# A change to a kernel

A Trainium2 kernel in Tile for eight cores. Each change is traced through the code before it is run; then its result is given, and at the end why.

## The inputs

From the reference program:

~~~python
D_MODEL = 2048
BATCH = 1
SEQ = 256
DEPTH = 2
CTX_LEN = 256
GRID_W = 64
EPS = 1e-6
SHORT_CONV = 3
A_DK = 128
A_DV = 128
A_HEADS = D_MODEL // 128
A_QK = A_HEADS * A_DK
A_WIDTH = A_HEADS * A_DV
DN_CHUNK = 64
B_WIDTH = D_MODEL
C_WIDTH = D_MODEL
C_GROUPS = D_MODEL // 128
C_CHUNK = 128
D_WIDTH = D_MODEL
D_GROUPS = 4
D_GW = D_WIDTH // D_GROUPS
POOL_RADII = (1, 2, 4, 8)
N_EVEN = (DEPTH + 1) // 2
N_ODD = DEPTH // 2
QKV_W = 2 * A_QK + A_WIDTH
EVEN_SPLITS = (QKV_W, QKV_W + A_WIDTH, QKV_W + A_WIDTH + 4 * A_HEADS,
               QKV_W + A_WIDTH + 4 * A_HEADS + B_WIDTH,
               QKV_W + A_WIDTH + 4 * A_HEADS + 2 * B_WIDTH,
               QKV_W + A_WIDTH + 4 * A_HEADS + 3 * B_WIDTH)
EVEN_COLS = QKV_W + A_WIDTH + 4 * A_HEADS + 4 * B_WIDTH
ODD_SPLITS = (2 * C_WIDTH, 3 * C_WIDTH, 3 * C_WIDTH + D_WIDTH)
ODD_COLS = 3 * C_WIDTH + 2 * D_WIDTH
kernel_name = 'hybrid_deltanet_shortconv_chunkmlp_pool_prefix_dit'
~~~

The reference program's inputs, by name, type and shape, before any split over the cores:

~~~text
x: bfloat16 [1, 256, 2048]
c: bfloat16 [1, 2048]
ctx: bfloat16 [1, 256, 2048]
c_ctx: bfloat16 [2048]
ada_w: bfloat16 [2, 2048, 6144]
ada_b: bfloat16 [2, 6144]
norm_w: bfloat16 [2, 2048]
e_w_in: bfloat16 [1, 2048, 16448]
e_conv_qkv: bfloat16 [1, 3, 6144]
e_a_log: bfloat16 [1, 2, 16]
e_dt_bias: bfloat16 [1, 2, 16]
e_head_norm: bfloat16 [1, 128]
e_conv_b: bfloat16 [1, 3, 2048]
e_w_out: bfloat16 [1, 4096, 2048]
o_w_in: bfloat16 [1, 2048, 10240]
o_ln_w: bfloat16 [1, 2048]
o_ln_b: bfloat16 [1, 2048]
o_w_s: bfloat16 [1, 16, 128, 128]
o_b_s: bfloat16 [1, 16, 128]
o_pool_w: bfloat16 [1, 4, 512, 512]
o_pool_scale: bfloat16 [1, 2048]
o_w_out: bfloat16 [1, 4096, 2048]
final_norm_w: bfloat16 [2048]
~~~

## The kernel

This version passes the check below. Parts that the changes do not touch are left out, as marked.

~~~python
import numpy as np
import ml_dtypes
import concourse.bass as bass
from concourse import mybir
BF = mybir.dt.bfloat16
F32 = mybir.dt.float32
ALU = mybir.AluOpType
ACT = mybir.ActivationFunctionType
AX = mybir.AxisListType
EPS = 1e-6
G8 = [list(range(8))]
RADII = (1, 2, 4, 8)
def dbg(*a):
    pass
# ... lines 15 to 32 left out
    same = half[:, None] == half[None, :]
# ... lines 34 to 54 left out
def kernel(tc, ins, outs):
    nc = tc.nc
    elog = {"V": [], "A": [], "P": []}
    elog_on = [False]
# ... lines 59 to 69 left out
    V, A, P, T = Logged(nc.vector, "V"), Logged(nc.scalar, "A"), Logged(nc.gpsimd, "P"), nc.tensor
    import contextlib
    es = contextlib.ExitStack()
    with es:
        sb = es.enter_context(tc.tile_pool(name="sb", bufs=1))
# ... lines 75 to 78 left out
        def tl(shape, dt, name, tag=None, bufs=1, pool=None):
            return (pool or cur[0]).tile(shape, dt, name=name, tag=tag or name, bufs=bufs)
        SLOT = {"ada0_0": 0, "ada0_1": 1, "w_k": 3, "w_v": 4, "w_q": 5, "ada0_2": 6, "ada1_0": 7, "ada1_1": 0, "ada1_2": 1, "w_cg": 2,
                "w_hb": 3, "w_bg": 4, "w_zb": 5, "w_za": 6, "wo01": 7, "wo00": 0, "w_vo": 1, "w_po0": 2, "w_po1": 3, "w_zd": 4, "w_uo": 5,
                "w_zc": 6, "wo11": 7, "wo10": 0}
        def w8(name, ncol=256):
            return sb.tile([128, 16, ncol], BF, name=name, tag="W8_%d" % SLOT[name])
        def ps(tag="m", bufs=5, dt=F32):
            n = 512 if dt == F32 else 1024
            return pp.tile([128, n], dt, name="ps_" + tag, tag="ps_" + tag, bufs=bufs)
        def w(shape, dt, tag, bufs=2):
            return cur[0].tile(shape, dt, name=tag, tag=tag, bufs=bufs)
        lab = [""]
        pl = {}
# ... lines 93 to 95 left out
        def mm(*a, **k):
            return rec(T.matmul(*a, **k))
# ... lines 98 to 108 left out
        def after(a, b, sync=True):
            cls = mybir.DependencyClass.Sync if sync else mybir.DependencyClass.NoSync
            tc.add_manual_dep(a.ins, b.ins.name, mybir.DependencyInfo(cls, mybir.DependencyReason.DATA), reason="load order")
# ... lines 112 to 128 left out
        for k_ in names:
# ... lines 130 to 151 left out
        def load_x(i):
            src = ins["x"][0] if i < 2 else ins["ctx"][0]
# ... lines 154 to 159 left out
        def C(name):
            o, ww = off[name]
            return cb[:, o:o + ww]
        def CF(name):
            o, ww = off[name]
            return cf[:, o:o + ww]
# ... lines 166 to 190 left out
        W = {}
        def load_w(name, src, coff, ncol=256, pieces=2):
            t_ = w8("w_" + name) if ncol == 256 else tl([128, 16, ncol], BF, "w_" + name)
# ... lines 194 to 197 left out
        def transpose_rows(src, name, pool=None):
# ... lines 199 to 215 left out
        v0 = transpose_rows(vr0, "v0", sb)
        def mod_g(out, wt, hh, ncol):
            for k in range(16):
                mm(out, lhsT=wt[:, k, hh * 128:hh * 128 + 128], rhs=cT[:, :, 0:ncol, k], start=(k == 0), stop=(k == 15))
                if k % 8 == 7:
                    yield
        pay0 = tl([128, 2, 4], F32, "pay0", pool=sb)
        pm = ps("m")
# ... lines 224 to 232 left out
        mods = tl([128, 8, 8], F32, "mods", pool=sb)
        with tc.collective(replica_groups=G8, shared_outs=[mods[:]], sems=1) as cc:
            inc = cc.remote_dma_broadcast_einops(mods[:], pay0[:].rearrange("p a b -> p (a b)"), remote_sem=cc.sems[0], repeat="R p f -> S p R f")
            cc.wait_inc(cc.sems[0], inc, acquire=[mods[:]])
        wab = tl([128, 16, 64], BF, "w_ab")
        after(load_x(3), payi)
        after(dma(out=wab[:], in_=win[:, :, 8192:8256]), payi)
# ... lines 240 to 249 left out
        for hf in (0, 1):
# ... lines 251 to 259 left out
        x32 = tl([64, 2048], F32, "x32")
# ... lines 261 to 299 left out
        lab[0] = "x32"
# ... lines 301 to 310 left out
        for k in range(16):
            if k % 8 == 0:
                lab[0] = "hT%d" % (k // 8)
                h_cols(range(k // 8 * 3, k // 8 * 3 + 3))
                if k == 0:
                    lab[0] = "v1"
                    v1 = transpose_rows(vr1, "v1", sb)
# ... lines 318 to 322 left out
        def gather(src, shape, dt, name, tag=None, bufs=1, pool=None):
            g = (pool or sb).tile([128, 8] + shape, dt, name=name, tag=tag or name, bufs=bufs)
            nd = "abc"[:len(shape)]
            pat = "R p %s -> S p R %s" % (" ".join(nd), " ".join(nd))
            with tc.collective(replica_groups=G8, shared_outs=[g[:]], sems=1) as cc:
                inc_ = cc.remote_dma_broadcast_einops(g[:], src, remote_sem=cc.sems[0], repeat=pat)
                cc.wait_inc(cc.sems[0], inc_, acquire=[g[:]])
            return g
# ... lines 331 to 337 left out
        lab[0] = "hT2"
        h_cols(range(6, 16))
        lab[0] = "pc"
        pc = ps("m")
# ... lines 342 to 352 left out
        lab[0] = ""
# ... lines 354 to 357 left out
        def inproj(wt, cols, ntok, tag="acc", bufs=2):
            p_ = ps(tag, bufs)
            m_ = cols.stop - cols.start
            for k in range(16):
                mm(p_[0:m_, 0:ntok], lhsT=wt[:, k, cols], rhs=hT[k][:, 0:ntok], start=(k == 0), stop=(k == 15))
                if k % 4 == 3:
                    yield
            return p_
        def run(g):
            try:
                while True:
                    next(g)
            except StopIteration as e_:
                return e_.value
        def conv3(src, ntok, taps, tag, eng=V):
            acc = w([128, ntok], F32, tag)
            A.activation(acc[:], src[:, 0:ntok], ACT.Copy, scale=taps[1])
            segs = [(0, 4, 64)] + ([(256, 1, 256)] if ntok == 512 else [])
            for o_, r_, l_ in segs:
                sv = src[:, o_:o_ + r_ * l_].rearrange("p (r l) -> p r l", r=r_)
                av = acc[:, o_:o_ + r_ * l_].rearrange("p (r l) -> p r l", r=r_)
                vrec.append(eng.scalar_tensor_tensor(av[:, :, 1:], sv[:, :, :-1], taps[0], av[:, :, 1:], ALU.mult, ALU.add))
                eng.scalar_tensor_tensor(av[:, :, :-1], sv[:, :, 1:], taps[2], av[:, :, :-1], ALU.mult, ALU.add)
            return acc
        def conv3p(src, ntok, taps, tag, slot):
            acc = tl([128, ntok], F32, tag, slot)
# ... lines 384 to 394 left out
        def silu2(out, src, ntok, tag):
            t_ = w([128, ntok], F32, tag, 1)
            A.activation(t_[:], src, ACT.Tanh, scale=0.5)
            vrec.append(V.scalar_tensor_tensor(out, t_[:], 1.0, src, ALU.add, ALU.mult))
        def taps3(idx, h):
            return [v1[:, jt * 6 + idx * 2 + h:jt * 6 + idx * 2 + h + 1] for jt in range(3)]
        def project(nm, idx, h, ntok):
            p_ = yield from inproj(W[nm], slice(h * 128, h * 128 + 128), ntok)
            acc = conv3(p_, ntok, taps3(idx, h), "cacc%d" % ntok)
            s2 = tl([128, ntok], BF, "s2%s%d" % (nm, h))
            silu2(s2[:], acc[:], ntok, "cth%d" % ntok)
            return s2
        def inv_norm(srcs, ntok, scale, name):
            nt = ntok // 128
            pq = ps("m")
            rn = tl([128, 2, nt], F32, name)
            for h in (0, 1):
                sq = w([128, ntok], BF, "sq%d" % ntok, 1)
                A.activation(sq[:], srcs[h][:], ACT.Square)
                for t in range(nt):
                    mm(pq[:, h * nt + t:h * nt + t + 1], lhsT=sq[:, t * 128:t * 128 + 128], rhs=C("ones")[:, 0:1], start=True, stop=True)
                V.tensor_scalar(rn[:, h, :], pq[:, h * nt:h * nt + nt], scale, 4 * EPS * scale, ALU.mult, ALU.add)
# ... lines 417 to 420 left out
        def chunk(n, d):
            s, m = n // 4, n % 4
            c_ = m if d == 0 else 3 - m
            return BASE[s] + 64 * c_, c_, c_ % 2
        HS = (slice(0, 64), slice(64, 128))
        MSEL = (slice(0, 4, 3), slice(1, 3))
        ab = tl([64, 2, 8, 32], F32, "ab", "dg", 2)
        for s in (0, 1):
            P.tensor_copy(ab[:, s], AB[0:64, :, s * 32:s * 32 + 32])
        ab = ab[:].rearrange("p s r t -> p (s r t)")
        first = len(bulkq)
# ... lines 432 to 441 stand in the diff
            return t_
        ada02 = w8("ada0_2")
        bulk(out=ada02[:], in_=ada_v[0][:, :, bass.ds(own + 4096, 256)])
        ada1 = []
        for t in range(3):
            ada1.append(w8("ada1_%d" % t))
            bulk(out=ada1[t][:], in_=ada_v[1][:, :, bass.ds(own + 2048 * t, 256)])
        for nm in ("cg", "hb", "bg", "zb", "za"):
            load_w(nm, win, bass.ds(own + offs[nm], 256))
        wo0 = load_wo(ins["e_w_out"][0], "wo0")
        xo = tl([128, 2, 256], BF, "xo", pool=sb)
# ... lines 453 to 455 left out
        dma(out=rct[:], in_=rcd[bass.ds(pid, 1), :].to_broadcast([128, 256]))
        load_w("vo", owin, bass.ds(own + 2048, 256))
        pg0 = pid - pid % 2
        load_w("po0", owin, bass.ds(pg0 * 256 + 6144, 256))
        load_w("po1", owin, bass.ds(pg0 * 256 + 6400, 256))
# ... lines 461 to 463 left out
        pw_ = tl([128, 4, 256], BF, "pw_", pool=sb)
        pwflat = ins["o_pool_w"][0].rearrange("g (k p) c -> p g k c", p=128)
        dma(out=pw_[:], in_=pwflat[:, bass.ds(pid // 2, 1), :, bass.ds((pid % 2) * 256, 256)].rearrange("p g k c -> p (g k) c"))
        ws = tl([128, 2, 128], BF, "ws", pool=sb)
        dma(out=ws[:], in_=ins["o_w_s"][0].rearrange("g p q -> p g q"))
        bs = tl([1, 256], BF, "bs", pool=sb)
        dma(out=bs[:], in_=ins["o_b_s"][0:1].rearrange("a g q -> a (g q)"))
        lnb = tl([1, 256], BF, "lnb", pool=sb)
# ... lines 472 to 474 left out
        lab[0] = "py"
        py = ps("m")
        pyv = py[:, 0:32].rearrange("p (n c) -> p n c", n=8)
        for n_ in range(8):
            for d in (0, 1):
                t0, _, hf = chunk(n_, d)
# ... lines 481 to 502 left out
        lv = ll[:].rearrange("p (u v c) -> p v u c", v=2, c=4)
        V.tensor_tensor(gbc[:], lv[:, :, :, 0:2], ncoef[:, :, 0:2].unsqueeze(2).to_broadcast([128, 2, 4, 2]), ALU.mult)
        gb = tl([128, 8, 4], F32, "gb")
        V.scalar_tensor_tensor(gb[:].rearrange("p (u v) c -> p u v c", v=2), ll[:].rearrange("p (u v c) -> p u v c", v=2, c=4), -1.0,
                               coef[:].unsqueeze(1).to_broadcast([128, 4, 2, 4]), ALU.mult, ALU.mult)
        dbg("gb", gb[:])
        dbg("yv", yv[:])
        lab[0] = "pgt"
        pgt = ps("m")
        for par in (0, 1):
            mm(pgt[0:8, par * 128:par * 128 + 128], lhsT=gbc[:, par].rearrange("p a b -> p (a b)"), rhs=CF("ident"), start=True, stop=True)
        pgs = pgt[0:8, 0:256].rearrange("p (a b) -> p a b", a=4)
# ... lines 515 to 523 left out
        V.tensor_tensor(X[:, :, 16:].rearrange("p a (b c) -> p a b c", c=16), X[:, :, 16:].rearrange("p a (b c) -> p a b c", c=16),
                        bo[:].rearrange("p (a b) -> p a b", a=4)[:, :, 0:3].unsqueeze(3).to_broadcast([8, 4, 3, 16]), ALU.add)
# ... lines 526 to 528 left out
        xoi = V.tensor_copy(Xo[:, 0, 1:3, :], X[:, 1:3, ::-1])
        V.tensor_tensor(Xo[:, 1], tot.to_broadcast([8, 4, 64]), Xo[:, 0], ALU.subtract)
        totd = tl([8, 4, 8], F32, "totd")
        P.tensor_tensor(totd[:], CF("ident")[0:8, 0:8].unsqueeze(1).to_broadcast([8, 4, 8]), tot.to_broadcast([8, 4, 8]), ALU.mult)
        lab[0] = "pg0"
        pg = ps("m")
        pgv = pg[:, 0:64].rearrange("p (q n h) -> p q n h", q=4, n=8)
        for par in (0, 1):
            for qi in (0, 1):
                if qi == 0:
# ... lines 539 to 546 stand in the diff
            o = tl([128, 8, 64], dt, name, tag, 2)
            eng.tensor_tensor(o[:], CF("id64").unsqueeze(1).to_broadcast([128, 8, 64]), cols8(ap), ALU.mult)
            return o
        def v8(ap):
            return ap[:].rearrange("p (a b) -> p a b", a=8)
# ... lines 552 to 569 stand in the diff
        for st_ in (0, 1):
            n0 = st_ * 4
            lab[0] = "pG%d" % st_
            pG = ps("m")
            pGs.append(pG)
            pGv = pG[:].rearrange("p (m h i) -> p m h i", m=4, h=2)
            for m in range(4):
                for h in (0, 1):
# ... lines 578 to 598 stand in the diff
            dgbs.append(diag(sc_[:, 3, n0:n0 + 4, :], BF, "dgb%d" % st_, "dgb", P if st_ else V))
            N = tl([128, 8, 64], BF, "N%d" % st_)
            V.tensor_tensor(N[:], v8(pGs[st_]), cols8(rkp[:, n0:n0 + 4, :]), ALU.mult)
# ... lines 602 to 608 stand in the diff
        for st_ in (0, 1):
            lab[0] = "pB%d" % st_
            pB = ps("m")
            mm(pB[:], lhsT=C("bones"), rhs=dgbs[st_][:].rearrange("p a b -> p (a b)"), start=True, stop=True)
            V.tensor_tensor(GB[st_][:], v8(pB), GB[st_][:], ALU.mult)
        for st_ in (0, 1):
            V.tensor_tensor(GB[st_][:], GB[st_][:], Es[st_][:], ALU.mult)
        Ns = GB
        lab[0] = "init"
        NL = [{}, {}]
# ... lines 619 to 624 stand in the diff
        for s in (0, 1):
            level_mask(1, s, V)
        for s in (0, 1):
            level_mask(4, s, P)
        for s in (0, 1):
            rt = w([128, 8, 2, 64], BF, "RT%d" % s)
            V.tensor_tensor(rt[:, :, 0, :], NL[s][1][:], idb, ALU.add)
            level_mask(2, s, V)
            pU = ps("m")
            for pr in range(8):
                for hs in HS:
                    mm(pU[hs, pr * 64:pr * 64 + 64], lhsT=NL[s][1][hs, pr, :], rhs=C("id64")[hs, :], start=True, stop=True)
            V.tensor_tensor(rt[:, :, 1, :], v8(pU), idb, ALU.add)
            RT[s] = rt
        def tok_major(src, pt):
            for t in range(4):
                for h in (0, 1):
                    tr(pt[:, t * 256 + h * 128:t * 256 + h * 128 + 128], src[h][:, t * 128:t * 128 + 128], C("ident"))
        rqp = tl([128, 4, 2], F32, "rqp")
        mcol = tl([128, 8], F32, "mcol", pool=sb)
        qT, tm, vT = [], [], []
        egl = tl([128, 8, 2, 2], F32, "egl")
        egc = tl([128, 4, 2], F32, "egc")
        dgqs = []
        def half_silu(acc, ntok, tag):
            t_ = w([128, ntok], F32, tag, 1)
            A.activation(t_[:], acc[:], ACT.Tanh, scale=0.5)
            return t_
        def silu_end(acc, t_, ntok, name, out):
            s2 = tl([128, ntok], BF, name)
            V.scalar_tensor_tensor(s2[:], t_[:], 1.0, acc[:], ALU.add, ALU.mult)
            out.append(s2)
        def conv_x(p_, h):
            taps = taps3(0, h)
            acc = w([128, 256], F32, "cacc256")
# ... lines 660 to 667 left out
        def fillers():
# ... lines 669 to 715 left out
            pq = ps("m")
# ... lines 717 to 727 left out
            kts = tl([128, 8, 128], BF, "kts")
            vts = tl([128, 8, 128], BF, "vts")
            AT = tl([128, 4, 2, 2, 64], BF, "AT")
# ... lines 731 to 737 left out
            pg = ps("m")
            for par in (0, 1):
                mm(pg[:, 0:16].rearrange("p (n h) -> p n h", h=2)[:, par::2, :], lhsT=Xo[:, 1, 2 * par:2 * par + 2, :].rearrange("p a b -> p (a b)"), rhs=CF("ident")[0:8, 0:8], start=True, stop=True)
            mm(pg[:, 16:48], lhsT=onesf[0:8, :], rhs=totd[:].rearrange("p a b -> p (a b)"), start=True, stop=True)
            yield
            sb0 = tl([128, 8, 2], F32, "sb0")
            V.tensor_tensor(sb0[:], gg[:, 0], gb[:, :, 2:4], ALU.add)
            A.activation(sc_[:, 1].rearrange("p n h -> p (n h)"), pg[:, 0:16], ACT.Exp)
            egh = tl([128, 2, 2, 4, 2], F32, "egh")
            A.activation(egh[:].rearrange("p v q u h -> p (v q u h)"), pg[:, 16:48], ACT.Exp)
            A.activation(sc_[:, 0], sb0[:], ACT.Exp)
            A.activation(egc[:], gg[:, 0, 4:8], ACT.Exp)
# ... lines 750 to 752 left out
            yield
            A.copy(vts[:].rearrange("p a b -> p (a b)"), pt[:])
            V.tensor_tensor(sc_[:, 0:2], sc_[:, 0:2], rkp[:].unsqueeze(1).to_broadcast([128, 2, 8, 2]), ALU.mult)
            for hf in (0, 1):
                for q in (0, 1):
                    tlx = q if hf == 0 else 1 - q
                    V.tensor_copy(rqp[HS[hf], MSEL[q], :], rqn[HS[hf], :, tlx].unsqueeze(1).to_broadcast([64, 2, 2]))
            for d in (0, 1):
                V.tensor_copy(egl[:, 0::2, d, :], egh[:, 0, d])
                V.tensor_copy(egl[:, 1::2, d, :], egh[:, 1, 1 - d])
            dgqs.append(diag(rqp[:], BF, "dgq", "dgb", P))
            pQ = ps("m")
            pQv = pQ[:].rearrange("p (m h i) -> p m h i", m=4, h=2)
            for m in range(4):
                for h in (0, 1):
                    for d in (0, 1):
                        t0, _, hf = chunk(4 + m, d)
                        mm(pQv[HS[hf], m, h, :], lhsT=kT[h][:, t0:t0 + 64], rhs=qT[h][:, t0:t0 + 64], start=True, stop=True)
# ... lines 771 to 794 stand in the diff
            rt = RT[s]
            pU = ps("m")
            ii = []
            for pr in range(8):
                for hs in HS:
                    ii.append(mm(pU[hs, pr * 64:pr * 64 + 64], lhsT=NL[s][b][hs, pr, :], rhs=rt[hs, pr, 1, :], start=True, stop=True))
            U = w([128, 8, 64], BF, "U%d" % s, 1)
            A.copy(U[:].rearrange("p a b -> p (a b)"), pU[:])
            Us[s] = U
        def stage_r(s, b):
            n0 = s * 4
            rt, U = RT[s], Us[s]
            ii = []
            if b == 32:
                pR = ps("m")
                ii.append(mm(v8(pR), lhsT=C("ident"), rhs=rt[:, :, 0, :], start=True, stop=True))
                for pr in range(8):
                    for hs in HS:
                        ii.append(mm(pR[hs, pr * 64:pr * 64 + 64], lhsT=U[hs, pr, :], rhs=rt[hs, pr, 0, :], start=False, stop=True, skip_group_check=True))
                    Ru[s] = tl([128, 8, 64], BF, "Ru%d" % s)
                Rw[s] = tl([128, 8, 64], BF, "Rw%d" % s)
                V.tensor_tensor(Ru[s][:], v8(pR), cols8(sc_[:, 2, n0:n0 + 4, :]), ALU.mult)
                V.tensor_tensor(Rw[s][:], v8(pR), cols8(sc_[:, 0, n0:n0 + 4, :]), ALU.mult)
                return
            rn = w([128, 8, 2, 64], BF, "RT%d" % s)
            for q in (1, 0):
                pR = ps("m")
                if q:
                    ii.append(mm(pR[:], lhsT=C("ident"), rhs=rt[:, q * 4:q * 4 + 4].rearrange("p a b c -> p (a b c)"), start=True, stop=True))
                kw = dict(start=False, stop=True, skip_group_check=True) if q else dict(start=True, stop=True)
                for pi in range(4):
                    pr = q * 4 + pi
                    for hs in HS:
                        ii.append(mm(pR[hs, pi * 128:pi * 128 + 64], lhsT=U[hs, pr, :], rhs=rt[hs, pr, 0, :], **kw))
                        ii.append(mm(pR[hs, pi * 128 + 64:pi * 128 + 128], lhsT=rt[hs, pr, 0, :], rhs=U[hs, pr, :], **kw))
                dst = rn[:, q * 4:q * 4 + 4].rearrange("p a b c -> p (a b c)")
                if q:
                    A.copy(dst, pR[:])
# ... lines 833 to 880 stand in the diff
                        V.tensor_tensor(o[:, MSEL[q], h, :], pv[:, MSEL[q], h, :], qT[h][:, c_ * 64:c_ * 64 + 64].unsqueeze(1).to_broadcast([128, 2, 64]), ALU.mult)
                qg.append(o)
            for hf in (0, 1):
                pw = ps("m")
                for m in range(4):
                    d = 0 if m % 2 == hf else 1
                    t0, c_, _ = chunk(4 + m, d)
                    for h in (0, 1):
                        mm(pw[:, (m * 2 + h) * 64:(m * 2 + h) * 64 + 64], lhsT=kts[HS[hf], (c_ // 2) * 2 + h, :], rhs=Rw[1][HS[hf], m * 2 + h, :], start=True, stop=True)
# ... lines 890 to 904 stand in the diff
                ti = c_ // 2
                for h in (0, 1):
                    mm(p1[HS[hf], h * 128:h * 128 + 128], lhsT=Ru[1][HS[hf], m * 2 + h, :], rhs=vts[HS[hf], ti * 2 + h, :], start=True, stop=False)
# ... lines 908 to 1015 stand in the diff
        xT = tl([128, 2, 256], F32, "xT")
        pt = ps("m", dt=BF)
        for t in (0, 1):
            for e in (0, 1):
                tr(pt[:, e * 256 + t * 128:e * 256 + t * 128 + 128], xo[:, t, e * 128:e * 128 + 128], C("ident"))
        V.tensor_copy(xT[:].rearrange("p a b -> p (a b)"), pt[:, 0:512])
        x2 = tl([128, 2, 256], F32, "x2")
        sq2 = tl([128, 2, 256], BF, "sq2")
        pss = ps("m")
        HB = []
        def split(dst, src):
            V.tensor_copy(dst[:, :, 0], src)
            V.tensor_tensor(dst[:, :, 1], src, dst[:, :, 0], ALU.subtract)
        for e in (0, 1):
            pay1 = tl([128, 258 + 4 * e], BF, "pay1%d" % e)
# ... lines 1031 to 1037 stand in the diff
            V.tensor_scalar(pay1[:, 0:256], x2[:, e, :], a1[e], None, ALU.mult)
            A.activation(sq2[:, e, :], x2[:, e, :], ACT.Square)
            if e:
                for t in (0, 1):
                    for e_ in (0, 1):
                        mm(pss[:, t:t + 1], lhsT=sq2[:, e_, t * 128:t * 128 + 128], rhs=C("ones")[:, 0:1], start=(e_ == 0), stop=(e_ == 1))
                split(pay1[:, 258:262].rearrange("p (t q) -> p t q", t=2), pss[:, 0:2])
            HB.append(gather(pay1[:], [258 + 4 * e], BF, "HB%d" % e, "GH%d" % e, 1, cur[0]))
        dbg("x2", x2[:])
        r1 = tl([128, 2], F32, "r1")
        V.tensor_reduce(r1[:], HB[1][:, :, 258:262].rearrange("p r (t q) -> p t r q", t=2), AX.XY, ALU.add)
# ... lines 1049 to 1051 left out
        for t in (0, 1):
            V.tensor_scalar(dr[:, t, :], CF("ident"), r1[:, t:t + 1], None, ALU.mult)
# ... lines 1054 to 1058 left out
        def hb(k, sl):
            return HB[k % 2][:, k // 2, sl]
        def tform(wt, h, name):
            p_ = ps("acc", 2)
            for i, k in enumerate(KO):
                mm(p_[:, 0:257], lhsT=wt[:, k, h * 128:h * 128 + 128], rhs=hb(k, slice(0, 257)), start=(i == 0), stop=(i == 15))
            o = w([128, 257], F32, name)
            V.tensor_tensor(o[:, 0:256], p_[:, 0:256], rrep[:], ALU.mult)
            V.tensor_copy(o[:, 256:257], p_[:, 256:257])
# ... lines 1068 to 1084 left out
            pp_ = ps("acc", 2)
# ... lines 1086 to 1092 left out
        def silu2b(o):
            hb_ = w([128, 1], F32, "hb_")
            V.tensor_scalar(hb_[:], o[:, 256:257], 0.5, None, ALU.mult)
            t_ = w([128, 256], F32, "cth256", 1)
# ... lines 1097 to 1107 left out
        for h in (0, 1):
            z = tform(W["zd"], h, "zt")
            z2 = silu2b(z)
# ... lines 1111 to 1117 left out
        YD = gather(yd[:], [512], BF, "YD", "G8", 2)
# ... lines 1119 to 1150 left out
        for h in (0, 1):
# ... lines 1152 to 1154 left out
            z2 = silu2b(tform(W["zc"], h, "zt2"))
# ... lines 1156 to 1164 left out
        YC = gather(yc[:], [512], BF, "YC", "G8", 2)
# ... lines 1166 to 1173 left out
            V.tensor_scalar(dg1[:, e, :], CF("ident"), gt1[e], None, ALU.mult)
# ... lines 1175 to 1180 left out
        for t in (0, 1):
            p_ = ps("acc", 2)
            order = [(YD, 16 + k, k) for k in range(16)] + [(YC, k, k) for k in range(16)]
# ... lines 1184 to 1203 left out
~~~

## The check

Each version is built for the chip and then run in the instruction-level simulator with its race detector on. The run must end, and the outputs must be finite and agree with the reference within bounds. A version can fail by a data race, a semaphore race, a deadlock, NaN or inf, wrong values, a read of memory that it has not written, or a refusal by the build. The simulator fills memory that was never written with NaN and refuses most reads of bytes that still belong to an earlier tile. Tile gives a tile its slot at its first write; tiles of one tag take their slots in the order in which the code first writes them, while other ready work may be reordered; a deadlock over slots is found when the kernel is built.

## Change 1, to the kernel above

~~~diff
--- before.py
+++ after.py
@@ -432,10 +432,10 @@
         load_w("q", win, bass.ds(own + offs["q"], 256))
         after(bulkq[first], abi)
         after(dma(out=cb[:, nf:], in_=cd[:, nf:]), abi)
-        def load_wo(src, name):
+        def load_wo(src, name, order_=(1, 0)):
             v_ = src.rearrange("(k p) c -> p k c", p=128)
             t_ = [None, None]
-            for hf in (1, 0):
+            for hf in order_:
                 t_[hf] = w8("%s%d" % (name, hf))
                 for q in (0, 1):
                     bulk(out=t_[hf][:, q * 8:q * 8 + 8, :], in_=v_[:, hf * 16 + q * 8:hf * 16 + q * 8 + 8, :])
@@ -539,8 +539,6 @@
                     mm(pgv[:, qi, par::2, :], lhsT=Xo[:, qi, 2 * par:2 * par + 2, :].rearrange("p a b -> p (a b)"), rhs=CF("ident")[0:8, 0:8], start=True, stop=True)
         gg = tl([128, 4, 8, 2], F32, "gg")
         V.tensor_copy(gg[:, 0].rearrange("p n h -> p (n h)"), pg[:, 0:16])
-        ngg = tl([128, 8, 2], F32, "ngg")
-        V.tensor_scalar(ngg[:].rearrange("p n h -> p (n h)"), pg[:, 0:16], -1.0, None, ALU.mult)
         def cols8(ap):
             return ap.rearrange("p n h -> p (n h)").unsqueeze(2).to_broadcast([128, 8, 64])
         def diag(ap, dt, name, tag, eng=V):
@@ -552,18 +550,33 @@
         lab[0] = "k"
         del vrec[:]
         kT = [run(project("k", 1, h, 512)) for h in (0, 1)]
+        Es, pes = [], []
+        for st_ in (0, 1):
+            n0 = st_ * 4
+            dg = diag(gg[:, 0, n0:n0 + 4, :], F32, "dg%d" % st_, "dg", P)
+            lab[0] = "pe%d" % st_
+            pe = ps("m")
+            mm(pe[:].rearrange("p (a b) -> p a b", a=2), lhsT=C("ident"), rhs=C("mneg").unsqueeze(1).to_broadcast([128, 2, 256]), start=True, stop=False)
+            mm(pe[:], lhsT=CF("bones"), rhs=dg[:].rearrange("p a b -> p (a b)"), start=False, stop=True)
+            pes.append(pe)
         lab[0] = "rk"
         after(vrec[0], xoi, False)
         elog_on[0] = True
         rkn = inv_norm(kT, 512, 1.0, "rkn")
+        sc_ = tl([128, 4, 8, 2], F32, "sc_")
+        A.activation(sc_[:, 2], gb[:, :, 2:4], ACT.Exp)
+        for st_ in (0, 1):
+            ef = tl([128, 8, 64], F32, "ef%d" % st_, "kts" if st_ else "AT")
+            V.tensor_tensor(ef[:], v8(pes[st_]), cols8(gg[:, 0, st_ * 4:st_ * 4 + 4, :]), ALU.subtract)
+            e_ = tl([128, 8, 64], BF, "E%d" % st_)
+            A.activation(e_[:].rearrange("p a b -> p (a b)"), ef[:].rearrange("p a b -> p (a b)"), ACT.Exp)
+            Es.append(e_)
         rkp = tl([128, 8, 2], F32, "rkp")
         for hf in (0, 1):
             for q in (0, 1):
                 tlx = q if hf == 0 else 1 - q
                 V.tensor_copy(rkp[HS[hf]].rearrange("p (s m) h -> p s m h", s=2)[:, :, MSEL[q], :],
                               rkn[HS[hf]].rearrange("p (s t) h -> p s t h", s=2)[:, ::-1, tlx, :].unsqueeze(2).to_broadcast([64, 2, 2, 2]))
-        sc_ = tl([128, 4, 8, 2], F32, "sc_")
-        A.activation(sc_[:, 2], gb[:, :, 2:4], ACT.Exp)
         V.tensor_scalar(sc_[:, 2], sc_[:, 2], 0.5, None, ALU.mult)
         V.tensor_tensor(sc_[:, 3], sc_[:, 2], rkp[:], ALU.mult)
         GB, pGs = [], []
@@ -578,21 +591,6 @@
                     for d in (0, 1):
                         t0, _, hf = chunk(n0 + m, d)
                         mm(pGv[HS[hf], m, h, :], lhsT=kT[h][:, t0:t0 + 64], rhs=kT[h][:, t0:t0 + 64], start=True, stop=True)
-        elog_on[0] = False
-        Es, dfi = [], []
-        for st_ in (0, 1):
-            n0 = st_ * 4
-            gcs = gg[:, 0, n0:n0 + 4, :]
-            dg = diag(gcs, F32, "dg%d" % st_, "dg", P)
-            lab[0] = "pe%d" % st_
-            pe = ps("m")
-            mm(pe[:].rearrange("p (a b) -> p a b", a=2), lhsT=C("ident"), rhs=C("mneg").unsqueeze(1).to_broadcast([128, 2, 256]), start=True, stop=False)
-            mm(pe[:], lhsT=CF("bones"), rhs=dg[:].rearrange("p a b -> p (a b)"), start=False, stop=False)
-            mm(v8(pe), lhsT=CF("ident"), rhs=cols8(ngg[:, n0:n0 + 4, :]), start=False, stop=True)
-            e_ = tl([128, 8, 64], BF, "E%d" % st_)
-            dfi.append(A.activation(e_[:].rearrange("p a b -> p (a b)"), pe[:], ACT.Exp))
-            Es.append(e_)
-        elog_on[0] = True
         dgbs = []
         for st_ in (0, 1):
             n0 = st_ * 4
@@ -602,7 +600,6 @@
             GB.append(N)
         lab[0] = "v"
         vp = [run(inproj(W["v"], slice(h * 128, h * 128 + 128), 512)) for h in (0, 1)]
-        elog["A"] += dfi
         vacc = [run(conv3p(vp[0], 512, taps3(2, 0), "caccp0", "vts")), None]
         lab[0] = ""
         k_, v_ = pl["k"], pl["v"]
@@ -619,6 +616,7 @@
         RT = [None, None]
         idb = C("id64").unsqueeze(1).to_broadcast([128, 8, 64])
         LV = (1, 2, 4, 8, 16, 32)
+        NF = (2, 2, 2, 2, 2, 2, 2)
         def level_mask(b, s, eng):
             NL[s][b] = tl([128, 8, 64], BF, "NL%d_%d" % (b, s))
             eng.tensor_tensor(NL[s][b][:], Ns[s][:], C("lv%d" % b).unsqueeze(1).to_broadcast([128, 8, 64]), ALU.mult)
@@ -771,24 +769,14 @@
             yield
             V.tensor_tensor(Es[1][:], v8(pQ), Es[1][:], ALU.mult)
             yield
-            yield "mods"
-            pm = ps("acc", 2)
-            MW = [ada02] + ada1
-            for t in range(4):
-                for hh in (0, 1):
-                    yield from mod_g(pm[:, (t * 2 + hh) * 2:(t * 2 + hh) * 2 + 2], MW[t], hh, 1)
-            yield
-            mc = tl([128, 8, 2], F32, "mc", pool=sb)
-            V.tensor_copy(mc[:].rearrange("p a b -> p (a b)"), pm[:, 0:16])
-            V.tensor_tensor(mcol[:], mc[:, :, 0], mc[:, :, 1], ALU.add)
-            V.tensor_tensor(mcol[:], mcol[:], v0[:, 36:44], ALU.add)
-            V.scalar_tensor_tensor(mcol[:, 4:6], mcol[:, 4:6], 1.0, v0[:, 46:48], ALU.add, ALU.mult)
         fl = fillers()
         done = []
         def fill(n_=1):
             for _ in range(n_):
-                if not done and next(fl) == "mods":
+                if not done and next(fl, "end") == "end":
                     done.append(1)
+                if done and n_ < 100:
+                    fill2()
         Ru, Rw = [None, None], [None, None]
         Us = {}
         def stage_u(s, b):
@@ -833,48 +821,72 @@
                 else:
                     V.tensor_tensor(dst, pR[:], rt[:, 0:4].rearrange("p a b c -> p (a b c)"), ALU.add)
             RT[s] = rn
-        lab[0] = "lv"
-        prev = None
-        for b in LV[1:]:
-            stage_u(0, b)
-            fill()
-            if prev:
-                stage_r(1, prev)
-                fill()
-            stage_r(0, b)
-            fill()
-            stage_u(1, b)
-            fill()
-            prev = b
-        stage_r(1, 32)
-        fill(1000)
-        kts, vts, AT = tm
-        elog_on[0] = False
-        lab[0] = ""
-        gt0, sh1, a1, gt1 = [[mcol[:, t * 2 + hh:t * 2 + hh + 1] for hh in (0, 1)] for t in range(4)]
-        seq = []
-        for g_ in ("w0", "x32", "w1", "hT0", "v1", "pab0", "hT1", "pab1", "hT2", "w2", "pc", "py", k_[:9], "pgt", k_[9:], "pg0", pl["rk"][:4], v_[:5], pl["rk"][4:], "pG0", "pG1", "pe0", "pe1", v_[5:16],
-                   "pB0", "pB1", v_[16:24], "init", v_[24:28], pl["lv"][:16], v_[28:], pl["lv"][16:]):
-            seq += pl[g_] if isinstance(g_, str) else g_
-        for q_ in (seq, elog["V"], elog["A"], elog["P"]):
-            for a_, b_ in zip(q_, q_[1:]):
-                after(b_, a_, False)
-        qg, wTn = [], []
+        qg, wTn, S, Ps, uws = [], [], [], {}, {}
+        def chain_u(n_):
+            s, m = n_ // 4, n_ % 4
+            kts, vts, _ = tm
+            na = 2 if n_ else 1
+            pu = ps("m")
+            puv = pu[:].rearrange("p (h a c) -> p h a c", h=2, a=2)
+            for d in (0, 1):
+                t0, c_, hf = chunk(n_, d)
+                ti = (1 - s) * 2 + c_ // 2
+                for h in (0, 1):
+                    mm(puv[HS[hf], h, 0, :], lhsT=Ru[s][HS[hf], m * 2 + h, :], rhs=vts[HS[hf], ti * 2 + h, :], start=True, stop=True)
+                    if n_:
+                        mm(puv[HS[hf], h, 1, :], lhsT=Rw[s][HS[hf], m * 2 + h, :], rhs=kts[HS[hf], ti * 2 + h, :], start=True, stop=True)
+            uw = w([128, 2, 2, 128], BF, "uw", 5)
+            for h in (0, 1):
+                A.mul(uw[:, h, 0:na, :], puv[:, h, 0:na, :], sc_[:, 1, n_, h:h + 1])
+            uws[n_] = uw
+            if n_:
+                pn = tl([128, 2, 2, 128], BF, "P%d" % n_, "P", 4)
+                P.tensor_tensor(pn[:].rearrange("p d h c -> p (d h) c"), C("ident").unsqueeze(1).to_broadcast([128, 4, 128]), egl[:, n_].rearrange("p d h -> p (d h)").unsqueeze(2).to_broadcast([128, 4, 128]), ALU.mult)
+                Ps[n_] = pn
+        def chain_p(n_):
+            kts = tm[0]
+            pq = ps("m")
+            for d in (0, 1):
+                t0, c_, hf = chunk(n_, d)
+                ti = (1 - n_ // 4) * 2 + c_ // 2
+                for h in (0, 1):
+                    mm(pq[:, (d * 2 + h) * 128:(d * 2 + h) * 128 + 128], lhsT=uws[n_][HS[hf], h, 1, :], rhs=kts[HS[hf], ti * 2 + h, :], start=True, stop=True)
+            pf = Ps[n_][:].rearrange("p d h c -> p (d h c)")
+            V.tensor_tensor(pf, pf, pq[:], ALU.subtract)
+        def chain_s(n_):
+            kts = tm[0]
+            sn = []
+            for d in (0, 1):
+                t0, c_, hf = chunk(n_, d)
+                ti = (1 - n_ // 4) * 2 + c_ // 2
+                p_ = ps("m")
+                for h in (0, 1):
+                    mm(p_[:, h * 128:h * 128 + 128], lhsT=kts[HS[hf], ti * 2 + h, :], rhs=uws[n_][HS[hf], h, 0, :], start=True, stop=(n_ == 0))
+                    if n_:
+                        mm(p_[:, h * 128:h * 128 + 128], lhsT=Ps[n_][:, d, h, :], rhs=S[-1][d][:, h, :], start=False, stop=True)
+                o = tl([128, 2, 128], BF, "S%d_%d" % (n_, d), "S%d" % d, 5)
+                (A.copy if d else V.tensor_copy)(o[:].rearrange("p h c -> p (h c)"), p_[:, 0:256])
+                sn.append(o)
+            S.append(sn)
         def x_prepare():
+            kts, _, AT = tm
+            V.tensor_tensor(egc[:], egc[:], rqp[:], ALU.mult)
+            dge = diag(egc[:], BF, "dge", "dgb", P)
             pB = ps("m")
             mm(pB[:], lhsT=C("bones"), rhs=dgqs[0][:].rearrange("p a b -> p (a b)"), start=True, stop=True)
+            yield
             Ev = Es[1][:].rearrange("p (m h) i -> p m h i", m=4)
             pBv = pB[:].rearrange("p (m h i) -> p m h i", m=4, h=2)
             for hf in (0, 1):
                 for q in (0, 1):
                     V.tensor_tensor(AT[HS[hf], MSEL[q], :, (hf + q) % 2, :], pBv[HS[hf], MSEL[q], :, :], Ev[HS[hf], MSEL[q], :, :], ALU.mult)
-            V.tensor_tensor(egc[:], egc[:], rqp[:], ALU.mult)
-            dge = diag(egc[:], BF, "dge", "dgb", P)
+            pr_ = []
             for hf, cn in ((0, "hlo"), (1, "hhi")):
-                pr_ = ps("m")
-                mm(pr_[:], lhsT=C(cn), rhs=dge[:].rearrange("p a b -> p (a b)"), start=True, stop=True)
+                pr_.append(ps("m"))
+                mm(pr_[hf][:], lhsT=C(cn), rhs=dge[:].rearrange("p a b -> p (a b)"), start=True, stop=True)
+                yield
                 o = tl([128, 4, 2, 64], BF, "qg%d" % hf)
-                pv = pr_[:].rearrange("p (m h i) -> p m h i", m=4, h=2)
+                pv = pr_[hf][:].rearrange("p (m h i) -> p m h i", m=4, h=2)
                 for q in (0, 1):
                     c_ = (0, 2)[q] if hf == 0 else (3, 1)[q]
                     for h in (0, 1):
@@ -890,15 +902,15 @@
                 o = tl([128, 4, 2, 64], BF, "wTn%d" % hf)
                 A.mul(o[:].rearrange("p b c e -> p (b c e)"), pw[:], -1.0)
                 wTn.append(o)
+            yield
         zer = tl([128, 1], BF, "zer")
         V.memset(zer[:], 0.0)
-        po = ps("o", 1)
-        mm(po[:], lhsT=C("ident"), rhs=zer[:].to_broadcast([128, 512]), start=True, stop=True)
-        pov = po[:].rearrange("p (h c i) -> p h c i", h=2, c=4)
         kw = dict(start=False, stop=True, skip_group_check=True)
-        def x_step(m):
+        vns = {}
+        def x_u(m):
             n_ = 4 + m
             Sx = S[n_ - 1]
+            vts = tm[1]
             p1 = ps("m")
             for d in (0, 1):
                 t0, c_, hf = chunk(n_, d)
@@ -908,108 +920,146 @@
                     mm(p1[HS[hf], h * 128:h * 128 + 128], lhsT=wTn[hf][:, m, h, :], rhs=Sx[d][:, h, :], start=False, stop=True)
             vn = w([128, 2, 128], BF, "vn", 2)
             V.tensor_copy(vn[:].rearrange("p h c -> p (h c)"), p1[:, 0:256])
+            vns[m] = vn
+        def x_o(m):
+            n_ = 4 + m
+            Sx, AT = S[n_ - 1], tm[2]
             for h in (0, 1):
                 for d in (0, 1):
                     t0, c_, hf = chunk(n_, d)
                     mm(pov[:, h, c_, :], lhsT=Sx[d][:, h, :], rhs=qg[hf][:, m, h, :], **kw)
-                mm(pov[:, h, (MSEL[0] if m in (0, 3) else MSEL[1]), :], lhsT=vn[:, h, :], rhs=AT[:, m, h], **kw)
-        S = []
-        for n_ in range(7):
-            s, m = n_ // 4, n_ % 4
-            pu = ps("m")
-            puv = pu[:].rearrange("p (h a c) -> p h a c", h=2, a=2)
-            for d in (0, 1):
-                t0, c_, hf = chunk(n_, d)
-                ti = (1 - s) * 2 + c_ // 2
-                for h in (0, 1):
-                    mm(puv[HS[hf], h, 0, :], lhsT=Ru[s][HS[hf], m * 2 + h, :], rhs=vts[HS[hf], ti * 2 + h, :], start=True, stop=True)
-                    if n_:
-                        mm(puv[HS[hf], h, 1, :], lhsT=Rw[s][HS[hf], m * 2 + h, :], rhs=kts[HS[hf], ti * 2 + h, :], start=True, stop=True)
-            na = 2 if n_ else 1
-            uw = w([128, 2, 2, 128], BF, "uw", 4)
-            for h in (0, 1):
-                A.mul(uw[:, h, 0:na, :], puv[:, h, 0:na, :], sc_[:, 1, n_, h:h + 1])
-            pn = [None, None]
-            for d in (0, 1):
-                t0, c_, hf = chunk(n_, d)
-                ti = (1 - s) * 2 + c_ // 2
-                if n_:
-                    pq = ps("m")
-                    pqv = pq[:, 0:256].rearrange("p (h c) -> p h c", h=2)
-                    for h in (0, 1):
-                        mm(pqv[:, h, :], lhsT=uw[HS[hf], h, 1, :], rhs=kts[HS[hf], ti * 2 + h, :], start=True, stop=True)
-                    pn[d] = tl([128, 2, 128], BF, "P%d_%d" % (n_, d), "P%d" % d, 5)
-                    P.tensor_tensor(pn[d][:], C("ident").unsqueeze(1).to_broadcast([128, 2, 128]), egl[:, n_, d, :].unsqueeze(2).to_broadcast([128, 2, 128]), ALU.mult)
-                    V.tensor_tensor(pn[d][:], pn[d][:], pqv, ALU.subtract)
-            sn = []
-            for d in (0, 1):
-                t0, c_, hf = chunk(n_, d)
-                ti = (1 - s) * 2 + c_ // 2
-                p_ = ps("m")
-                for h in (0, 1):
-                    mm(p_[:, h * 128:h * 128 + 128], lhsT=kts[HS[hf], ti * 2 + h, :], rhs=uw[HS[hf], h, 0, :], start=True, stop=(n_ == 0))
-                    if n_:
-                        mm(p_[:, h * 128:h * 128 + 128], lhsT=pn[d][:, h, :], rhs=S[-1][d][:, h, :], start=False, stop=True)
-                o = tl([128, 2, 128], BF, "S%d_%d" % (n_, d), "S%d" % d, 5)
-                (A.copy if d else V.tensor_copy)(o[:].rearrange("p h c -> p (h c)"), p_[:, 0:256])
-                sn.append(o)
-            S.append(sn)
-            if n_ == 2:
-                x_prepare()
-            if n_ >= 4:
-                x_step(n_ - 4)
-        x_step(3)
-        lab[0] = "mods"
-        for _ in fl:
-            pass
-        lab[0] = ""
-        after(pl["mods"][0], pl["lv"][-1], False)
+                mm(pov[:, h, (MSEL[0] if m in (0, 3) else MSEL[1]), :], lhsT=vns[m][:, h, :], rhs=AT[:, m, h], **kw)
         yb = tl([128, 2, 256], BF, "yb")
         za2 = []
-        for h in (0, 1):
-            cols = slice(h * 128, h * 128 + 128)
-            pc_ = run(inproj(W["cg"], cols, 256))
-            cs = w([128, 256], F32, "cs", 1)
-            A.copy(cs[:], pc_[:, 0:256])
-            ph = run(inproj(W["hb"], cols, 256))
-            ch = w([128, 256], F32, "ch", 1)
-            V.tensor_tensor(ch[:], ph[:, 0:256], cs[:], ALU.mult)
-            taps = [v1[:, 18 + 2 * jt + h:19 + 2 * jt + h] for jt in range(3)]
-            acc = conv3(ch, 256, taps, "cacc256")
-            pb = run(inproj(W["bg"], cols, 256))
-            V.tensor_tensor(acc[:], acc[:], pb[:, 0:256], ALU.mult)
-            pz = run(inproj(W["zb"], cols, 256))
-            z2 = w([128, 256], F32, "z2")
-            silu2(z2[:], pz[:, 0:256], 256, "cth256")
-            V.scalar_tensor_tensor(yb[:, h, :], acc[:], 0.5, z2[:], ALU.mult, ALU.mult)
-        for h in (0, 1):
-            pz = run(inproj(W["za"], slice(h * 128, h * 128 + 128), 256))
-            z2 = tl([128, 256], F32, "za2%d" % h)
-            silu2(z2[:], pz[:, 0:256], 256, "cth256")
-            V.tensor_scalar(z2[:], z2[:], 0.5, v1[:, 24:25], ALU.mult, ALU.mult)
-            za2.append(z2)
-        dbg("yb", yb[:])
-        YB = gather(yb[:].rearrange("p a b -> p (a b)"), [512], BF, "YB", "G8", 2)
+        def proj_x(nm, h):
+            return inproj(W[nm], slice(h * 128, h * 128 + 128), 256)
+        def silu_x(pz, out):
+            t_ = w([128, 256], F32, "cth256", 1)
+            A.activation(t_[:], pz[:, 0:256], ACT.Tanh, scale=0.5)
+            yield
+            V.scalar_tensor_tensor(out, t_[:], 1.0, pz[:, 0:256], ALU.add, ALU.mult)
+        def branch():
+            mc = tl([128, 8, 2], F32, "mc", pool=sb)
+            MW = [ada02] + ada1
+            for t in range(4):
+                pm = ps("acc", 2)
+                for hh in (0, 1):
+                    yield from mod_g(pm[:, hh * 2:hh * 2 + 2], MW[t], hh, 1)
+                V.tensor_copy(mc[:, t * 2:t * 2 + 2].rearrange("p a b -> p (a b)"), pm[:, 0:4])
+            P.tensor_tensor(mcol[:], mc[:, :, 0], mc[:, :, 1], ALU.add)
+            P.tensor_tensor(mcol[:], mcol[:], v0[:, 36:44], ALU.add)
+            P.tensor_scalar(mc[:, 4:6, 0], mcol[:, 4:6], 1.0, None, ALU.add)
+            P.tensor_tensor(mcol[:, 4:6], mc[:, 4:6, 0], v0[:, 46:48], ALU.mult)
+            yield "mods"
+            for h in (0, 1):
+                pz = yield from proj_x("za", h)
+                z2 = tl([128, 256], F32, "za2%d" % h)
+                yield from silu_x(pz, z2[:])
+                P.tensor_scalar(z2[:], z2[:], 0.5, v1[:, 24:25], ALU.mult, ALU.mult)
+                za2.append(z2)
+            yield "za"
+            for h in (0, 1):
+                pc_ = yield from proj_x("cg", h)
+                cs = w([128, 256], F32, "cs", 1)
+                A.copy(cs[:], pc_[:, 0:256])
+                ph = yield from proj_x("hb", h)
+                ch = w([128, 256], F32, "ch", 1)
+                V.tensor_tensor(ch[:], ph[:, 0:256], cs[:], ALU.mult)
+                taps = [v1[:, 18 + 2 * jt + h:19 + 2 * jt + h] for jt in range(3)]
+                pb = yield from proj_x("bg", h)
+                acc = conv3(ch, 256, taps, "cacc256")
+                V.tensor_tensor(acc[:], acc[:], pb[:, 0:256], ALU.mult)
+                pz = yield from proj_x("zb", h)
+                z2 = w([128, 256], F32, "z2")
+                yield from silu_x(pz, z2[:])
+                V.scalar_tensor_tensor(yb[:, h, :], acc[:], 0.5, z2[:], ALU.mult, ALU.mult)
+        br, got = branch(), []
+        def fill2(n_=1, until=None):
+            while n_ > 0 and not (until and until in got):
+                n_ -= 1
+                try:
+                    r_ = next(br)
+                    if r_:
+                        got.append(r_)
+                except StopIteration:
+                    break
+        lab[0] = "lv"
+        prev = None
+        for b in LV[1:]:
+            stage_u(0, b)
+            fill()
+            if prev:
+                stage_r(1, prev)
+                fill()
+            stage_r(0, b)
+            fill()
+            stage_u(1, b)
+            fill()
+            prev = b
+        chain_u(0)
+        stage_r(1, 32)
+        chain_u(1)
+        fill(1000)
+        xp = x_prepare()
+        chain_p(1)
+        chain_u(2)
+        chain_s(0)
+        fill2(NF[0])
+        chain_p(2)
+        chain_u(3)
+        next(xp)
+        po = ps("o", 1)
+        mm(po[:], lhsT=C("ident"), rhs=zer[:].to_broadcast([128, 512]), start=True, stop=True)
+        pov = po[:].rearrange("p (h c i) -> p h c i", h=2, c=4)
+        for n_ in range(1, 7):
+            chain_s(n_)
+            if n_ < 5:
+                chain_p(n_ + 2)
+            if n_ < 4:
+                chain_u(n_ + 3)
+            next(xp, None)
+            if n_ >= 4:
+                x_o(n_ - 4)
+            if n_ >= 3:
+                x_u(n_ - 3)
+            fill2(NF[n_])
+        x_o(3)
+        fill2(1000, "za")
         sqo = w([128, 512], BF, "sq512", 1)
         A.activation(sqo[:], po[:], ACT.Square)
+        fill2(2)
         pq = ps("m")
         for q in range(4):
             mm(pq[:, q:q + 1], lhsT=sqo[:, q * 128:q * 128 + 128], rhs=C("ones")[:, 0:1], start=True, stop=True)
         ro = tl([128, 4], F32, "ro")
         V.tensor_scalar(ro[:], pq[:, 0:4], 1.0 / 128, EPS, ALU.mult, ALU.add)
         rpow(ro[:])
-        dro = tl([128, 4, 128], BF, "dro", "dgb", 2)
-        for q in range(4):
-            V.tensor_scalar(dro[:, q, :], C("ident"), ro[:, q:q + 1], None, ALU.mult)
-        prr_ = ps("m")
-        mm(prr_[:], lhsT=C("ones"), rhs=dro[:].rearrange("p a b -> p (a b)"), start=True, stop=True)
         yo = tl([128, 512], BF, "yo")
         oz = tl([128, 512], F32, "oz", "df")
         for h in (0, 1):
             V.tensor_tensor(oz[:, h * 256:h * 256 + 256], po[:, h * 256:h * 256 + 256], za2[h][:], ALU.mult)
+        fill2(4)
+        dro = tl([128, 4, 128], BF, "dro", "dgb", 2)
+        V.tensor_tensor(dro[:], C("ident").unsqueeze(1).to_broadcast([128, 4, 128]), ro[:].unsqueeze(2).to_broadcast([128, 4, 128]), ALU.mult)
+        fill2(2)
+        prr_ = ps("m")
+        mm(prr_[:], lhsT=C("ones"), rhs=dro[:].rearrange("p a b -> p (a b)"), start=True, stop=True)
         V.tensor_tensor(yo[:], oz[:], prr_[:], ALU.mult)
         dbg("yo", yo[:])
+        fill2(1000)
+        elog_on[0] = False
+        lab[0] = ""
+        gt0, sh1, a1, gt1 = [[mcol[:, t * 2 + hh:t * 2 + hh + 1] for hh in (0, 1)] for t in range(4)]
+        seq = []
+        for g_ in ("w0", "x32", "w1", "hT0", "v1", "pab0", "hT1", "pab1", "hT2", "w2", "pc", "py", k_[:9], "pgt", k_[9:], "pg0", pl["rk"][:4], "pe0", "pe1", v_[:16], pl["rk"][4:], "pG0", "pG1",
+                   v_[16:24], "pB0", "pB1", "init", v_[24:28], pl["lv"][:16], v_[28:], pl["lv"][16:]):
+            seq += pl[g_] if isinstance(g_, str) else g_
+        for q_ in (elog["V"], elog["A"], elog["P"]):
+            for a_, b_ in zip(q_, q_[1:]):
+                after(b_, a_, False)
         YO = gather(yo[:], [512], BF, "YO", "G8", 2)
+        dbg("yb", yb[:])
+        YB = gather(yb[:].rearrange("p a b -> p (a b)"), [512], BF, "YB", "G8", 2)
         gd.close()
         cur[0] = es.enter_context(tc.tile_pool(name="l1", bufs=1, reuse_waits="tile"))
         wo1 = load_wo(ins["o_w_out"][0], "wo1")
@@ -1031,7 +1081,7 @@
             V.tensor_copy(pay1[:, 256:257], sh1[e])
             V.memset(pay1[:, 257:258], 0.0)
             p_ = ps("acc", 2)
-            order = [(YB, 16 + k, k) for k in range(16)] + [(YO, k, k) for k in range(16)]
+            order = [(YO, k, k) for k in range(16)] + [(YB, 16 + k, k) for k in range(16)]
             for i, (Y, wk_, k) in enumerate(order):
                 mm(p_[:, 0:256], lhsT=wo0[wk_ // 16][:, wk_ % 16, e * 128:e * 128 + 128], rhs=Y[:, k // 2, (k % 2) * 256:(k % 2) * 256 + 256], start=(i == 0), stop=(i == 31))
             V.scalar_tensor_tensor(x2[:, e, :], p_[:, 0:256], gt0[e], xT[:, e, :], ALU.mult, ALU.add)
~~~

### Trace

1. Hunks in order.
 - `load_wo` gains `order_=(1, 0)`, the old value.
 - `ngg` goes.
 - The `pe` block moves ahead of `inv_norm`. Its third matmul is replaced by a VectorE subtraction into `ef0`/`ef1` (tags "AT", "kts"), and `dfi` goes.
 - `NF` is added.
 - The mods work leaves `fillers` for a new generator `branch`; `fill` calls `fill2` once the fillers end.
 - The chain becomes `chain_u`, `chain_p`, `chain_s` (tags "uw" 5, "P" 4, "S0"/"S1" 5).
 - `x_prepare` becomes a generator; `x_step` splits into `x_u` and `x_o`.
 - `dro` becomes one instruction.
 - The order chain loses `seq`; YO is gathered before YB; `order` swaps the two halves.

2. The `pe` move. The first matmul, `start=True, stop=False`, covers all 512 columns; the second adds with `start=False, stop=True`. Nothing else opens a group in that bank. Then `V.tensor_tensor(ef[:], v8(pes[st_]), cols8(...), ALU.subtract)` has one PSUM input, which the Trainium skill's PSUM page allows VectorE. `v8`, `cols8`, `diag` and `gb` all stand above their uses. mneg + G_i − g gives the old exponent, in fp32. "m" tiles live at the peak: pe0, pe1, pq, pG0, pG1, which is five of five, and pe0/pe1 are released by the subtractions before pB0.

3. Do `ef0`/`ef1` collide with AT and kts? Each is 8·64·4 = 2048 bytes; `kts` is 8·128·2 = 2048 and `AT` 4·2·2·64·2 = 2048. The last reads of ef are the two Exp activations, traced before the fillers first write kts and before `x_prepare` writes AT. The slot wait covers the reuse.

4. `sc_` moves up: its Exp into `sc_[:, 2]` still precedes the 0.5 multiply. `ngg` had its printed readers only in the removed block; hidden lines are not judged.

5. `chain_u(0)` now runs before `fill(1000)` and unpacks `kts, vts, _ = tm`. Has the filler run far enough? The loop over b = 2, 4, 8, 16, 32 gives 3 + 4·4 = 19 `fill()` calls. `stage_r(0, 32)` comes after 17 and reads `sc_[:, 0]`, which the filler segment with `V.tensor_tensor(sc_[:, 0:2], ...)` must have produced; the version above passes with that same count. `A.copy(vts...)` precedes that line in the segment; the egl copies follow it with no yield between. The tm extension is in unprinted lines. AT is created before this segment, and no printed line after it extends tm. So vts, `sc_[:, 1]` and egl exist by 17 fills, as far as the printed lines show.

6. `fill` and the end of the fillers: `next(fl, "end") == "end"` sets `done`, and then `fill2()` advances `branch`. `fill(1000)` does not call `fill2`, since `n_ < 100` is false. `fill2`, `br` and `got` are defined before the first `fill()`. No filler "acc" tile can interleave with branch tiles.

7. Chain order: u0, u1, p1, u2, s0, p2, u3. Then n=1: s1, p3, u4; n=2: s2, p4, u5; n=3: s3, p5, u6; n=4: s4, p6; n=5, 6: s only. `uws[n]` and `Ps[n]` exist before each reader.
 - uw: u5 is the sixth of five slots and needs slot 0, last read by s0. It is free.
 - P: P5 needs P1's slot, last read by s1; P6 needs P2's, read by s2. Both precede.
 - S: S5 needs S0's slot, read in s1; S6 needs S1's, read in s2. Both precede.

8. `x_prepare`: one `next` before the loop reaches the yield after pB. n=1 writes AT and issues pr_[0]; n=2 builds qg0 and issues pr_[1]; n=3 builds qg1 and both wTn. `x_u(0)` runs at n=3 after that and reads `S[3]`, just appended. `x_o(0)` runs at n=4 with qg, AT and `vns[0]` ready. The last, `x_o(3)`, reads `S[6]` and `vns[3]`. "vn" holds two: `vns[m]` is read at the next n before the next `x_u`. The one dge/dgq question, tag "dgb" with 2 slots: dge takes dgb1's slot, read by pB1 long before; dro takes dgq's, read by pB.

9. Zeroing and accumulation groups. `po` is opened over 512 columns with start, and every later write is `start=False`, so nothing clears its bits. In `chain_s` the h=0 pair finishes before h=1's start clears the bank's bits; the Trainium skill's PSUM page says a start clears bits, not data, so the finished h=0 sum stays. `chain_p` uses four single matmuls. In `mod_g`, hh=0 finishes before hh=1 starts.

10. `branch`. `mc` takes `pm[:, 0:4]` into `mc[:, 2t:2t+2]`, the old index (t·2+hh)·2+c. The GpSimd operations touch only mcol, mc, v0, z2 and v1, all SBUF, each on its own partitions. (m+1)·v0 is the old formula. "acc" has two slots: pc_ is freed by `A.copy`, ph by the multiply, pb by its multiply, pz by the final op. "cth256" has one slot held across a yield, but the chain code run there does not use it.

11. Weights: za is now read before cg, while loads queue cg, hb, bg, zb, za. Can this close a cycle? hb, bg and zb wait for w_k, w_v and w_q, read by earlier code; za waits for ada0_2, read by mods, also earlier. wo01, wo00 and vo wait for ada1_0..2, likewise; po0 waits for cg, whose reads need nothing behind po0 in the queue. There is no cycle.

12. Dropping `seq` leaves TensorE order to the scheduler. Those edges were NoSync ordering hints; data edges and slot waits remain. Could free PE order deadlock slots? The V, A and P chains follow code order, slots of each tag go in code order, and each tile's consumers precede the write that needs its slot, so code order itself satisfies every edge, the weight loads aside, which step 11 follows.

13. YO before YB: the labels move with `order`: YO uses `wo0[0]` at k, YB `wo0[1]`; start and stop go by i. "G8" still alternates two slots, and YD follows all reads of YO and YB through the HB gathers. Space: uw adds 1024 bytes, the P tags go from 5120 to 4096, ngg leaves; no growth.

14. Weighing: no fault follows from the printed lines. The riskiest access is `chain_u(0)`'s early read of vts and `sc_[:, 1]`, closed by `stage_r(0, 32)` already needing the same filler segment after 17 fills. Second is unpinned PE order over the five "m" banks. The forecast is a pass.

Verdict before the run: it passes the check (chance of passing: 77 in 100).

### Result

The version failed with a data race.

~~~text
concourse.bass_interp.WorkerRaceCondition: Worker process crashed during simulation: 1 (exit code 1), 2 (exit code 1), 3 (exit code 1), 4 (exit code 1), 5 (exit code 1), 6 (exit code 1), 7 (exit code 1), 8 (exit code 1)
Worker 1 raised bass_rust.PsumBankConflict: PSUM bank conflict (core 0): PE WRITE(ps_m_1642) and the earlier PE WRITE(ps_m_1642) both use PSUM bank 1, partitions 0-31, and nothing orders them: the earlier instruction is PE instruction #1891 and engine PE is only synchronized with PE instructions through #1875. PSUM collision: two Tensor Engine matmuls from different row tiles (stationary operands at SBUF partitions 64 and 0, tiling mode 64x128) write the same PSUM bank quadrant (partitions 0-127 and 0-127) without ordering. The PE array runs different row tiles of one tiling mode concurrently; [cut]
Prior Instruction I-1644 :  PE Matmult out=[dt.float32@ps_m_1642_set+128:[[512, 128], [1, 128]]] in=[dt.bfloat16@kts_1302_set+66176:[[1024, 64], [1, 128]], dt.bfloat16@uw_1637_set+33152:[[512, 64], [1, 128]]] start_tensor_calc=True stop_tensor_calc=True tile_size=(64, 128) tile_position=(64, 0) ldweights=False  layer=timed_kernel
Current Instruction I-1645 :  PE Matmult out=[dt.float32@ps_m_1642_set+256:[[512, 128], [1, 128]]] in=[dt.bfloat16@kts_1302_set+768:[[1024, 64], [1, 128]], dt.bfloat16@uw_1637_set+128:[[512, 64], [1, 128]]] start_tensor_calc=True stop_tensor_calc=True tile_size=(64, 128) tile_position=(0, 0) ldweights=False  layer=timed_kernel
Prior Instruction Traceback:
File "kernel.py", line 1004, in kernel
chain_p(1)
File "kernel.py", line 853, in chain_p
mm(pq[:, (d * 2 + h) * 128:(d * 2 + h) * 128 + 128], lhsT=uws[n_][HS[hf], h, 1, :], rhs=kts[HS[hf], ti * 2 + h, :], start=True, stop=True)
File "kernel.py", line 97, in mm
re
~~~

## Trying a fix

The message names two matmuls of `chain_p(1)` into one tile, `ps_m_1642` in PSUM bank 1: I-1644 reads its stationary operand at partition 64 and writes at +128 (d=0, h=1); I-1645 reads at partition 0 and writes at +256 (d=1, h=0). `chunk` gives `c_` = m for d=0 and 3 - m for d=1, so `hf` always differs and the two directions are two 64-row tiles. Disjoint columns do not separate them. The change set this off by hoisting `pq = ps("m")` out of the direction loop. Each direction needs its own bank, as the old chain had. `chain_s` already does this, while `chain_u` and `x_u` pair each row tile with its own output partitions. The extra bank makes six "m" tiles span the time `pB` or a `pr_` tile is held, against five buffers. Those matmuls should therefore be issued just before their readers.

~~~diff
--- before.py
+++ after.py
@@ -846,12 +846,12 @@
         def chain_p(n_):
             kts = tm[0]
-            pq = ps("m")
             for d in (0, 1):
                 t0, c_, hf = chunk(n_, d)
                 ti = (1 - n_ // 4) * 2 + c_ // 2
+                pq = ps("m")
                 for h in (0, 1):
-                    mm(pq[:, (d * 2 + h) * 128:(d * 2 + h) * 128 + 128], lhsT=uws[n_][HS[hf], h, 1, :], rhs=kts[HS[hf], ti * 2 + h, :], start=True, stop=True)
-            pf = Ps[n_][:].rearrange("p d h c -> p (d h c)")
-            V.tensor_tensor(pf, pf, pq[:], ALU.subtract)
+                    mm(pq[:, h * 128:h * 128 + 128], lhsT=uws[n_][HS[hf], h, 1, :], rhs=kts[HS[hf], ti * 2 + h, :], start=True, stop=True)
+                pf = Ps[n_][:, d].rearrange("p h c -> p (h c)")
+                V.tensor_tensor(pf, pf, pq[:, 0:256], ALU.subtract)
         def chain_s(n_):
             kts = tm[0]
@@ -873,7 +873,7 @@
             V.tensor_tensor(egc[:], egc[:], rqp[:], ALU.mult)
             dge = diag(egc[:], BF, "dge", "dgb", P)
+            yield
             pB = ps("m")
             mm(pB[:], lhsT=C("bones"), rhs=dgqs[0][:].rearrange("p a b -> p (a b)"), start=True, stop=True)
-            yield
             Ev = Es[1][:].rearrange("p (m h) i -> p m h i", m=4)
             pBv = pB[:].rearrange("p (m h i) -> p m h i", m=4, h=2)
@@ -883,7 +883,7 @@
             pr_ = []
             for hf, cn in ((0, "hlo"), (1, "hhi")):
+                yield
                 pr_.append(ps("m"))
                 mm(pr_[hf][:], lhsT=C(cn), rhs=dge[:].rearrange("p a b -> p (a b)"), start=True, stop=True)
-                yield
                 o = tl([128, 4, 2, 64], BF, "qg%d" % hf)
                 pv = pr_[hf][:].rearrange("p (m h i) -> p m h i", m=4, h=2)
~~~

Each `pq` now takes matmuls of one `hf` only, so no bank receives two row tiles there. `chain_p` takes two "m" tiles, each read by its own subtraction at once. The moved yields keep their number: AT is still built at n=1, qg0 at n=2, qg1 and wTn at n=3, and no "m" tile is held over a chain step. SBUF use is unchanged. The remaining risk is another fault that the race hid, such as reordered TensorE work or the branch's slots. Chance of passing: 77 in 100.

The patched version passed the check.

The run confirms the cause in the simulator; the patched version was not run on a chip. The patch cures the fault. The moved yields give up issuing the `pB` and `pr_` matmuls a chain step before their readers. "Should therefore be issued" is unproven: the six tiles are counted rightly, but those read earlier can free their slots. The printed lines show no further place to mend.

## Why change 1 failed

The deciding rule: the Trainium skill's PSUM page says two TensorE writes from different row tiles of one tiling mode must not meet in one bank and quadrant. Queue order alone does not keep such a pair apart. Before the change `pq = ps("m")` stood inside the direction loop, so each bank saw one row tile. The skill page measured error 1004 at 4 or more fp32 columns, so the 128 columns here would harm a chip too; this kernel was not run on one.

The trace in hindsight. Step 9 stopped short: "`chain_p` uses four single matmuls" is true, but it settles only the accumulation bits. Which partitions the operands start at, `uws[n_][HS[hf], h, 1, :]`, was never put beside the output `pq[:, ...]`. A neighbour that the try does not name shows the guard: `pw` is opened per hf.

Step 7 traced the chain order and the slots of uw, P and S, and never evaluated hf. Step 14's "no fault follows from the printed lines" is false: `chunk`, `HS` and `chain_p` are all printed, and the fault follows from them. Its second risk, unpinned PE order, is not what failed: the pair in the message stands in code order, and the patched version leaves that order unpinned and passed.

To carry over. When a change merges per-direction PSUM tiles into one, list for each matmul the operand's start partition and the output's bank and quadrants: matmuls from different row tiles of one tiling mode, such as 64-row contractions starting at 0 and at 64, need separate banks, separate output quadrants, or a wait or an explicit drain for the earlier one's completion, whatever their columns.
